# Conditioned multi-branch mixer block with a seven-product (Strassen-style) feed-forward layer

A Trainium2 kernel in Tile, and a series of changes to it. Each change is traced through the code, then its result is given.

The kernel modulates normalised tokens with adaptive scales and shifts, projects them into several branches (causal convolution, gating, pooling, short convolution), projects back, and runs a gated feed-forward layer. The operands of the large matmuls are split into a high and a low F32R part, and `mm3` adds three products in PSUM. PSUM is shared between six one-bank tiles of tag "ps" and one two-bank tile of tag "pc". SBUF tags circulate through the list `free` by `slot` and `drop`, and side work runs as generators that `step()` advances between matmul groups. The framework tracks reads and writes of each tile, places the waits, and gives a slot on only when all accesses of the earlier tile are done.

## The inputs

The reference program's inputs, by name, type and shape:

~~~text
x_prompt: float32 [1, 1024, 1024]
x_sample: float32 [8, 1, 1024]
c_prompt: float32 [1, 1024]
c_sample: float32 [8, 1024]
state_conv_a: float32 [1, 8, 30, 256]
state_pool_b: float32 [1, 8, 15, 256]
state_conv_d: float32 [1, 8, 2, 256]
w_ada: float32 [1, 1024, 6144]
b_ada: float32 [1, 6144]
g_pre_mix: float32 [1, 1024]
g_post_mix: float32 [1, 1024]
w_in: float32 [1, 1024, 2048]
conv_a_w: float32 [1, 31, 256]
conv_a_b: float32 [1, 256]
ln_a_g: float32 [1, 256]
ln_a_b: float32 [1, 256]
pool_w: float32 [1, 4, 64, 64]
pool_scale: float32 [1, 256]
ln_c_g: float32 [1, 256]
ln_c_b: float32 [1, 256]
sgu_w: float32 [1, 4, 128, 128]
sgu_b: float32 [1, 4, 128]
conv_d_w: float32 [1, 3, 256]
w_out: float32 [1, 1024, 1024]
g_pre_ffn: float32 [1, 1024]
g_post_ffn: float32 [1, 1024]
w_gate: float32 [1, 1024, 2816]
w_up: float32 [1, 1024, 2816]
w_down: float32 [1, 2816, 1024]
~~~

## The kernel

This version passes the check below. Parts that the changes do not touch are left out, as marked.

~~~python
import numpy as np
import concourse.bacc as bacc
import concourse.bass as bass
import concourse.tile as tile
from concourse import mybir
from concourse.bass_utils import run_bass_kernel_spmd
F32 = mybir.dt.float32
F32R = mybir.dt.float32r
I32 = mybir.dt.int32
AF = mybir.ActivationFunctionType
ALU = mybir.AluOpType
P = 128
D = 1024
KD = 8
SEQ = 1024
ND = 8
T = SEQ + ND
GW = 256
DFF = 2816
W = 344
NC = 3
NT = DFF // P
KH = NT // 2
CW = (256, 256, 260, 260)
CO = (0, 256, 512, 772)
CP = (256, 256, 260, 252)
CM = 260
G0 = 512
ORDER_GU = ("P1", "P6", "P5", "P7", "P2", "P3", "P4")
ORDER_DN = ("P1", "P6", "P7", "P4", "P5", "P3", "P2")
NP = 3
RMS_EPS = 1e-6
LN_EPS = 1e-5
VB, VGPRE, VGPOST, VGFFN, VGPF = 0, 48, 56, 64, 72
VCAW, VCAB, VLAG, VLAB, VPS, VCDW, VINVW, VEPS, VW00, VB0 = 80, 142, 144, 146, 148, 150, 156, 158, 159, 161
NV = 163
IN_ORDER = [2, 0, 3, 1]
def build(nc, tc, a, o, dr):
    from contextlib import ExitStack
    ctx = ExitStack()
    with ctx:
        const = ctx.enter_context(tc.tile_pool(name="const", bufs=1))
        big = ctx.enter_context(tc.tile_pool(name="big", bufs=1))
        sm = ctx.enter_context(tc.tile_pool(name="sm", bufs=2))
        pp = ctx.enter_context(tc.tile_pool(name="pp", bufs=1, space=bass.MemoryType.PSUM))
        def psum():
            return pp.tile([P, 512], F32, tag="ps", name="ps", bufs=6)
        def psum_two():
            return pp.tile([P, 1024], F32, tag="pc", name="pc", bufs=1)
        def psum_eight():
            two = psum_two()
            return [psum() for _ in range(3)] + [two[:, :512]] + [psum() for _ in range(3)] + [two[:, 512:]]
        tagof, keep, rings = {}, [], {}
        def bt(shape, dt, tag, name):
            t = big.tile(shape, dt, tag=tag, name=name)
            tagof[id(t)] = tag
            keep.append(t)
            return t
        def ring(nm, n=3):
            i = rings.get(nm, 0)
            rings[nm] = (i + 1) % n
            return f"{nm}{i}"
        free = []
        wrs = ["wr0", "wr1", "wr2"]
        def slot(shape, name, dt=F32):
            return bt(shape, dt, free.pop(0), name)
        def drop(*tiles):
            for t in tiles:
                free.append(tagof.pop(id(t)))
        def load(shape, src, name, tag=None):
            t = const.tile(shape, F32, name=name, tag=tag or name)
            nc.sync.dma_start(out=t, in_=src)
            return t
        sides = []
        def step():
            for g in list(sides):
                if next(g, "end") == "end":
                    sides.remove(g)
        def drain(g):
            if g in sides:
                sides.remove(g)
            for _ in g:
                pass
        def put(dst, src, n=2):
            def g():
                for _ in range(n):
                    yield
                nc.sync.dma_start(out=dst, in_=src)
            sides.append(g())
        cs = sm.tile([P, KD, 32], F32, tag="tmp", name="cs", bufs=4)
        nc.sync.dma_start(out=cs, in_=a["c"])
        xk = [big.tile([P, T], F32, tag=f"y{k}", name=f"x{k}") for k in range(KD)]
        def x_load(part):
            for k in range(KD):
                if part == 0:
                    nc.sync.dma_start(out=xk[k][:, 0:2 * W], in_=a["xa"][k])
                else:
                    nc.sync.dma_start(out=xk[k][:, 2 * W:T], in_=a["xb"][k])
# ... lines 99 to 101 left out
        ones = const.tile([P, P], F32, name="ones")
        nc.vector.memset(ones, 1.0)
        def v(i, n=1):
            return vec[:, i:i + n]
        def fetch(src, kt, n):
            raw = bt([P, kt, n], F32, wrs.pop(0), "wr")
            nc.sync.dma_start(out=raw, in_=src)
            return raw
# ... lines 110 to 120 left out
        def add_weights(src, kt=KD, n=P, tags=None, lo_eng=None):
            stream.append((src, kt, n, tags, lo_eng))
        def w_fetch():
            if stream:
                e = stream.pop(0)
                inflight.append((fetch(*e[:3]), e))
# ... lines 127 to 135 left out
        def w_next():
            if inflight or stream:
                w_split()
            w_fetch()
        def w_take():
            if not ready:
                w_next()
            return ready.pop(0)
        def mm3(out, w, x, start, stop, more=False):
            (wh, wl), (xh, xl) = w, x
            nc.tensor.matmul(out, wh, xh, start=start, stop=False, skip_group_check=more)
            nc.tensor.matmul(out, wh, xl, start=False, stop=False, skip_group_check=more)
            nc.tensor.matmul(out, wl, xh, start=False, stop=stop, skip_group_check=more)
        def cols(c):
            return slice(W * c, W * c + W)
        def npc(c):
            return W if c < 2 else W - ND
        DS = slice(W - ND, W)
        sig = sm.tile([P, KD, 32], F32, tag="tmp", name="csig", bufs=4)
        nc.scalar.activation(out=sig, in_=cs, func=AF.Sigmoid)
        csil = const.tile([P, KD, 32], F32, tag="q3", name="csil")
        nc.vector.tensor_tensor(out=csil, in0=cs, in1=sig, op=ALU.mult)
        mod = const.tile([P, 12, 4, 9], F32, name="mod")
        gmul = {}
        for nm in ("g1", "gt1", "g2", "gt2"):
            gmul[nm] = const.tile([P, KD, 9], F32, name=nm)
        def ada_fetch(s, q, start=False):
            if start:
                t = big.tile([P, 2, 4, P], F32, tag=("y8", "y9", "y11", "y13")[q] if s % 2 else f"t{q}", name="adas")
            else:
                t = bt([P, 2, 4, P], F32, wrs.pop(0), "wr")
            nc.sync.dma_start(out=t, in_=a["wada"][s, q])
            return t
        def ada_mm(acc, q, piece):
            for kk in range(2):
                k = 2 * q + kk
                for g in range(4):
                    nc.tensor.matmul(acc[32 * g:32 * g + 32, :P], csil[:, k, :], piece[:, kk, g, :], start=(k == 0), stop=(k == KD - 1))
        def ada_evac(acc, eng):
            st = sm.tile([P, P], F32, tag="ada", name="ada", bufs=1)
            (eng.copy if eng is nc.scalar else eng.tensor_copy)(out=st, in_=acc[:, :P])
            return st
        def ada_turn(st):
            tp = psum()
            nc.tensor.transpose(tp[:, :P], st, ident)
            return tp
        def ada_finish(s, st, tp=None):
            tp = tp or ada_turn(st)
            tv = tp[:, :P].rearrange("p (g r) -> p g r", g=4)[:, :, 0:9]
            nc.vector.tensor_tensor(out=mod[:, s], in0=tv, in1=v(VB + 4 * s, 4)[:, :, None].to_broadcast([P, 4, 9]), op=ALU.add)
            if s < 4:
                t0 = 2 * s
                nc.vector.scalar_tensor_tensor(out=gmul["g1"][:, t0:t0 + 2], in0=mod[:, s, 2:4], scalar=1.0,
                                               in1=v(VGPRE + t0, 2)[:, :, None].to_broadcast([P, 2, 9]), op0=ALU.add, op1=ALU.mult)
            else:
                t = s - 4
                nc.gpsimd.tensor_scalar(out=gmul["gt1"][:, t], in0=mod[:, s, 0], scalar1=v(VGPOST + t), scalar2=None, op0=ALU.mult)
                nc.gpsimd.tensor_scalar(out=gmul["g2"][:, t], in0=mod[:, s, 2], scalar1=1.0, scalar2=v(VGFFN + t),
                                        op0=ALU.add, op1=ALU.mult)
                nc.gpsimd.tensor_scalar(out=gmul["gt2"][:, t], in0=mod[:, s, 3], scalar1=v(VGPF + t), scalar2=None, op0=ALU.mult)
# ... lines 196 to 212 left out
        def sh1(k):
            return mod[:, k // 2, k % 2]
        def sh2(k):
            return mod[:, 4 + k, 1]
        def newton(vv, y, t, p, out):
# ... lines 218 to 226 left out
        def newton_step(vv, y, t, out):
            nc.vector.tensor_tensor(out=t, in0=y, in1=y, op=ALU.mult)
            nc.vector.scalar_tensor_tensor(out=t, in0=vv, scalar=-0.5, in1=t, op0=ALU.mult, op1=ALU.mult)
            nc.vector.scalar_tensor_tensor(out=out, in0=t, scalar=1.5, in1=y, op0=ALU.add, op1=ALU.mult)
        def small_rsqrt(src, n, out, scale, eps):
            m = src.shape[0]
            vv = sm.tile([P, 9], F32, tag="nv", name="nv")[:m, :n]
            y = sm.tile([P, 9], F32, tag="ny", name="ny")[:m, :n]
            t = sm.tile([P, 9], F32, tag="nt", name="nt")[:m, :n]
            p = sm.tile([P, 9], F32, tag="np", name="np")[:m, :n]
            nc.vector.tensor_scalar(out=vv, in0=src, scalar1=scale, scalar2=eps, op0=ALU.mult, op1=ALU.add)
            newton(vv, y, t, p, out)
        def wide_r(S, tag, W=W, root=True):
            ps = psum()
            nc.tensor.matmul(ps[:, :W], ones, S, start=True, stop=True)
            y = sm.tile([P, W], F32, tag="nw1", name="nw1", bufs=1)
            t = sm.tile([P, W], F32, tag="nw2", name="nw2", bufs=1)
            r = vv = const.tile([P, W], F32, tag=tag, name="r")
# ... lines 245 to 249 left out
            else:
                p = sm.tile([P, W], F32, tag="tmp", name="nw3", bufs=4)[:, :W]
# ... lines 252 to 254 left out
        def compact_r(S, n, out):
            nb = -(-n // P)
            offs = [min(P * b, n - P) for b in range(nb)]
            m9 = sm.tile([P, 9], F32, tag="ns", name="ns")
# ... lines 259 to 265 left out
            r9 = sm.tile([P, 9], F32, tag="nr", name="nr")
            small_rsqrt(m9[:, :nb], nb, r9[:, :nb], 1.0 / D, RMS_EPS)
            yield
            for b0 in range(0, nb, 4):
                ps = psum()
                w0 = 0
                for b in range(b0, min(b0 + 4, nb)):
                    dg = sm.tile([P, P], F32, tag="dg", name="dg")
# ... lines 274 to 280 left out
        def w0_fetch(q):
            w0[q] = fetch(a["w_first"][q], 2, 4 * P)
        def w0_split(q, lo_eng=None):
            hi = lo = None
            if q == 3:
                hi = big.tile([P, 2, 4 * P], F32R, tag="y14", name="w0h")
                lo = big.tile([P, 2, 4 * P], F32R, tag="y15", name="w0l")
            w0[q] = split(w0[q], 2, 4 * P, hi, lo, lo_eng=lo_eng)
        def first_w(j):
            return lambda k: tuple(t[:, k % 2, P * j:P * j + P] for t in w0[k // 2])
        for j, n in enumerate(IN_ORDER):
            w_in[n] = first_w(j)
        def tile_w(w):
            return lambda k: (w[0][:, k], w[1][:, k])
        rx = big.tile([P, 2 * W], F32, tag="y12", name="rx")
        Sx = big.tile([P, 2 * W], F32, tag="y10", name="Sx")
        def x_stat(S, cl, sq_tile, eng):
            for k in range(KD):
                if k == 0:
# ... lines 300 to 304 left out
        def rx_out(dst):
            return lambda ps, t0, n: nc.scalar.copy(out=dst[:, t0:t0 + n], in_=ps[:, :n])
        st_pieces = {}
        def next_slice(s):
            w0_fetch(s)
            for q in range(4):
                st_pieces[s, q] = ada_fetch(s, q, True)
        next_slice(0)
        x_stat(Sx, slice(0, 2 * W), lambda k: big.tile([P, 2 * W], F32, tag=f"y{13 if k % 2 else 11}", name="sqx"), nc.vector)
        comp = compact_r(Sx, 2 * W, rx_out(rx))
        next(comp)
        hh = [big.tile([P, T], F32R, tag=f"h{k}", name=f"hh{k}") for k in range(KD)]
        hl = [big.tile([P, T], F32R, tag=f"h{8 + k}", name=f"hl{k}") for k in range(KD)]
        yt = {}
        def modulate(src, G, S, r, hi, lo, k, c):
            for _ in modulate_steps(src, G, S, r, hi, lo, k, c):
                pass
        def modulate_steps(src, G, S, r, hi, lo, k, c):
            n0 = npc(c)
            tmp = sm.tile([P, W], F32, tag="tmp", name="tmp", bufs=4)
# ... lines 325 to 330 left out
            if c == 2:
                td = sm.tile([P, ND], F32, tag="td", name="td", bufs=2)
# ... lines 333 to 345 left out
        def hx(k, c):
            return hh[k][:, cols(c)], hl[k][:, cols(c)]
        def h_tiles(k2, c):
            gs = [h_tile(k, c) for k in k2]
            for g in gs:
                next(g)
            for g in gs:
                next(g, None)
        def h_tile(k, c):
            return modulate_steps(xk[k][:, cols(c)], gmul["g1"], sh1, rx[:, cols(c)] if c < 2 else rx2, hh[k][:, cols(c)], hl[k][:, cols(c)], k, c)
        def ks(s):
            return 2 * s, 2 * s + 1
        acc = psum()
        for q in range(4):
            ada_mm(acc, q, st_pieces.pop((0, q)))
        w0_split(0)
        st = ada_evac(acc, nc.scalar)
        next_slice(1)
        next(comp)
# ... lines 365 to 367 left out
        ada_finish(0, st, tp)
        for c in range(2):
            h_tiles(ks(0), c)
        two = psum_two()
        for key, bank in zip(accs, [psum() for _ in range(5)] + [two[:, :512], two[:, 512:]]):
            first[key] = bank
        for s in range(4):
            for j, (n, c) in enumerate(accs):
                for k in ks(s):
                    mm3(first[n, c][:, :W], w_in[n](k), hx(k, c), k == 0, k == KD - 1)
                if s == 2 and j == 5:
                    Sx2 = sm.tile([P, W], F32, tag="nw1", name="Sx2", bufs=1)
                    x_stat(Sx2, slice(2 * W, T), lambda k: sm.tile([P, W], F32, tag="tmp", name="sqx", bufs=4), nc.vector)
                    rx2 = const.tile([P, W], F32, tag="p3", name="rx2")
# ... lines 382 to 384 left out
                if s < 3:
                    if j == 0:
                        w0_split(s + 1)
                        acc = psum()
                    for q in ((0, 1, 2, 3), (0, 1, 2), (0, 1, 2))[s] if j == 1 else (3,) if j == 3 and s else ():
                        ada_mm(acc, q, st_pieces.pop((s + 1, q)))
                    if j == (3 if s else 1):
                        st = ada_evac(acc, nc.scalar)
                    if j == (4 if s else 2):
                        ada_finish(s + 1, st)
# ... lines 395 to 413 left out
        def ytiles(k, th, tl):
            yt[k] = (bt([P, 2, G0], F32R, th, f"ya{k}"), bt([P, 2, T - G0], F32R, tl, f"yb{k}"))
        def y_parts(k, t0, t1):
            for g, (b0, b1) in enumerate(((0, G0), (G0, T))):
                s0, s1 = max(t0, b0), min(t1, b1)
                if s0 < s1:
                    yield yt[k][g][:, 0, s0 - b0:s1 - b0], yt[k][g][:, 1, s0 - b0:s1 - b0], slice(s0 - t0, s1 - t0)
        def y_split(k, src, tk, lo_eng=None):
            for hi, lo, s in y_parts(k, tk.start, tk.stop):
                nc.scalar.copy(out=hi, in_=src[:, s])
                (lo_eng or nc.vector).tensor_tensor(out=lo, in0=src[:, s], in1=hi.bitcast(F32), op=ALU.subtract)
        za, ca = {}, {}
        state = {}
        sg = {}
        def a_start(i):
            za[i] = big.tile([P, 30 + SEQ], F32, tag=f"y{12 + i}", name=f"za{i}")
            nc.gpsimd.memset(za[i][:, 0:30], 0.0)
            sg[i] = big.tile([P, T], F32, tag=f"t{i}", name="sg")
        def gate(i):
            def fn(ps, c):
                nc.scalar.activation(out=sg[i][:, cols(c)], in_=ps[:, :W], func=AF.Sigmoid)
            return fn
        def value(i):
            def fn(ps, c):
                n0 = npc(c)
                nc.vector.tensor_tensor(out=za[i][:, 30 + W * c:30 + W * c + n0], in0=ps[:, :n0], in1=sg[i][:, W * c:W * c + n0], op=ALU.mult)
                if c == 2:
                    nc.vector.tensor_tensor(out=sta[:, i, :, 30], in0=ps[:, DS], in1=sg[i][:, SEQ:T], op=ALU.mult)
            return fn
        def conv_a(per):
            for i in range(2):
                ca[i] = big.tile([P, T], F32, tag=f"y{14 + i}", name=f"ca{i}")
                acc = psum_two()
                nc.vector.tensor_scalar(out=acc, in0=za[i][:, 0:SEQ], scalar1=v(VCAW + 31 * i), scalar2=v(VCAB + i),
                                        op0=ALU.mult, op1=ALU.add)
                for j in range(1, 31):
                    nc.vector.scalar_tensor_tensor(out=acc if j < 30 else ca[i][:, :SEQ], in0=za[i][:, j:j + SEQ],
                                                   scalar=v(VCAW + 31 * i + j), in1=acc, op0=ALU.mult, op1=ALU.add)
                    if (j - 1) % per[i] == per[i] - 1:
                        yield
                nc.sync.dma_start(out=o["nap"][:, i], in_=za[i][:, SEQ:SEQ + 30])
            nc.sync.dma_start(out=o["nas"], in_=sta[:, :, :, 1:31])
            for i in range(2):
                t = sm.tile([P, ND, 31], F32, tag="nrm", name="cad", bufs=4)
                nc.gpsimd.tensor_tensor(out=t, in0=sta[:, i], in1=v(VCAW + 31 * i, 31)[:, None, :].to_broadcast([P, ND, 31]), op=ALU.mult)
                nc.vector.tensor_reduce(out=ca[i][:, SEQ:T], in_=t, axis=mybir.AxisListType.X, op=ALU.add)
                nc.vector.tensor_scalar(out=ca[i][:, SEQ:T], in0=ca[i][:, SEQ:T], scalar1=v(VCAB + i), scalar2=None, op0=ALU.add)
            yield
            for i in range(2):
                ytiles(i, f"y{12 + i}", f"t{4 + i}")
            nrm = ln_a((0, 1, 2, 3))
            yield from pause(3)
            ln_a_back((0, 1, 2, 3), nrm)
            state["a0"] = True
            yield
            nrm = ln_a((4, 5, 6, 7))
            yield from pause(3)
            ln_a_back((4, 5, 6, 7), nrm)
            yield
            nrm = ln_a((8,))
            yield from pause(5)
            ln_a_back((8,), nrm)
        def pause(n):
            for _ in range(n):
                yield
        def ln_a(grp):
            ng = len(grp)
            m = P if grp[0] < 8 else ND
            mv = sm.tile([P, 4, 2], F32, tag="mv", name="mv")
            rs = sm.tile([P, 4], F32, tag="rs", name="rs")
# ... lines 484 to 491 left out
            for j, b in enumerate(grp):
                st = sm.tile([P, 6], F32, tag="bst", name="bst")
# ... lines 494 to 497 left out
            for j, b in enumerate(grp):
                nr = sm.tile([P, GW], F32, tag="nrm", name="nrm", bufs=4)
# ... lines 500 to 516 left out
        def c_start():
            for j in range(2):
                vn[j] = big.tile([P, 4, GW], F32, tag=f"t{2 + j}", name=f"vn{j}")
        def v_units(wv):
            for grp in ((0, 1, 2, 3), (4,), (5, 6, 7), (8,)):
                ng = len(grp)
                m = P if grp[0] < 8 else ND
                mv = sm.tile([P, 4, 2], F32, tag="mv", name="mv")
                rs = sm.tile([P, 4], F32, tag="rs", name="rs")
                pss = []
                for j, b in enumerate(grp):
# ... lines 528 to 535 left out
                    st = sm.tile([P, 6], F32, tag="bst", name="bst")
# ... lines 537 to 540 left out
                for j, b in enumerate(grp):
                    if b == 8:
                        vds[0] = sm.tile([P, GW], F32, tag="nrm", name="vd", bufs=4)[:ND]
# ... lines 544 to 547 left out
        def uu(i):
            def fn(ps, c):
                if c == 0:
                    cu[i] = big.tile([P, T], F32, tag=f"t{i}", name=f"cu{i}")
                nc.scalar.copy(out=cu[i][:, cols(c)], in_=ps[:, :W])
            return fn
        def sgu(i):
            ytiles(4 + i, f"y{8 + 2 * i}", f"y{9 + 2 * i}")
            for hb in range(2):
# ... lines 557 to 562 left out
                t = const.tile([P, 4, P], F32, tag="p3", name="sgt")
# ... lines 564 to 566 left out
                if hb == 1:
                    ps = psum()
                    nc.tensor.transpose(ps[:, :ND], vds[0][:, P * i:P * i + P], ident[:ND, :ND])
                    td = sm.tile([P, ND], F32, tag="td", name="td", bufs=2)
# ... lines 571 to 575 left out
        def bb(i):
            def fn(ps, c):
                if c == 0:
                    zb[i] = big.tile([P, 16 + SEQ], F32, tag="y3" if i else "y0", name="z")
# ... lines 580 to 585 left out
        def pool(i):
            z = zb[i]
            put(o["nbp"][:, i], z[:, SEQ + 1:SEQ + 16], 1)
            sa = big.tile([P, 16 + SEQ], F32, tag="y1", name="sa")
            sb = big.tile([P, 16 + SEQ], F32, tag="t0" if i else "y2", name="sb")
# ... lines 591 to 604 left out
            sd = sm.tile([P, ND], F32, tag="td", name="td", bufs=2)
# ... lines 606 to 608 left out
            t16 = sm.tile([P, 16], F32, tag="t16", name="t16")
# ... lines 610 to 625 left out
        def dc(i):
            def fn(ps, c):
                if c == 0:
                    zd[i] = big.tile([P, 2 + SEQ], F32, tag="t3" if i else "t1", name="zd")
# ... lines 630 to 635 left out
        def dh(i):
            def fn(ps, c):
                n0 = npc(c)
                sl = zd[i][:, 2 + W * c:2 + W * c + n0]
                nc.vector.tensor_tensor(out=sl, in0=ps[:, :n0], in1=sl, op=ALU.mult)
                if c == 2:
                    nc.vector.tensor_tensor(out=std[:, i, :, 2], in0=ps[:, DS], in1=std[:, i, :, 2], op=ALU.mult)
            return fn
        def conv_d(i):
            cd[i] = big.tile([P, T], F32, tag="t0" if i else "t2", name="cd")
# ... lines 646 to 653 left out
        def db(i):
            def fn(ps, c):
                if c == 0:
                    ytiles(6 + i, f"y{2 * i}", f"y{2 * i + 1}")
                sl = cd[i][:, cols(c)]
                nc.vector.tensor_tensor(out=sl, in0=ps[:, :W], in1=sl, op=ALU.mult)
                y_split(6 + i, sl, cols(c))
            return fn
# ... lines 662 to 701 left out
        for idx, (n, fn) in enumerate(order):
# ... lines 703 to 708 left out
            for c in range(NC):
# ... lines 710 to 716 left out
                elif c == 0:
                    w_split()
                    if n == 10:
                        w_split()
                elif c == 1:
                    w_fetch()
            if n in (6, 7):
                sides.append(sgu(n - 6))
            if n in (4, 5):
                sides.append(pools[n - 4])
            if n in (14, 15):
                sides.append(conv_d(n - 14))
        while "a0" not in state:
            step()
        wo = []
        def wo_tile(n):
            while len(wo) <= n:
                wo.append(w_take())
            return wo[n]
        V = nc.vector
        BL = (("P1", "P2"), ("B12", "P3"))
        def room(n):
            while len(free) < n:
                yield
        def compact(S, w, wait=4):
            offs = [min(P * b, w - P) for b in range(-(-w // P))]
            nb = len(offs)
            m9 = sm.tile([P, 9], F32, tag="ns", name="ns")
            ps = psum()
            for b, t0 in enumerate(offs):
                nc.tensor.matmul(ps[:, P * b:P * b + P], S[:, t0:t0 + P], ones, start=True, stop=True)
            V.tensor_copy(out=m9[:, :nb], in_=ps[:, :P * nb].rearrange("p (b j) -> p b j", j=P)[:, :, 0])
            r9 = sm.tile([P, 9], F32, tag="nr", name="nr")
            small_rsqrt(m9[:, :nb], nb, r9[:, :nb], 1.0 / D, RMS_EPS)
            dg = sm.tile([P, 3, P], F32, tag="tmp", name="dg", bufs=4)
            for b in range(nb):
                V.tensor_scalar(out=dg[:, b], in0=ident, scalar1=r9[:, b:b + 1], scalar2=None, op0=ALU.mult)
            yield from pause(wait)
            ps = psum()
            for b, t0 in enumerate(offs):
                skip = P * b - t0
                nc.tensor.matmul(ps[:, t0 + skip:t0 + P], ones, dg[:, b, skip:], start=True, stop=True)
            return ps
        def sq_tile(Q, src, n):
            nc.scalar.activation(out=Q[:, n if n < 2 else 2 + n % 2], in_=src, func=AF.Square)
        def sq_add(Q, n, eng):
            if n % 2 and n > 1:
                eng.tensor_tensor(out=Q[:, 0:2], in0=Q[:, 0:2], in1=Q[:, 2:4], op=ALU.add)
            if n == KD - 1:
                eng.tensor_tensor(out=Q[:, 0], in0=Q[:, 0], in1=Q[:, 1], op=ALU.add)
        def squares(Q, halves, eng, each=1):
            for n2 in range(4):
                nc.scalar.activation(out=Q[:, 0:2] if n2 == 0 else Q[:, 2:4], in_=halves[n2 // 2][:, 2 * (n2 % 2):2 * (n2 % 2) + 2], func=AF.Square)
                sq_add(Q, 2 * n2 + 1, eng)
                yield from pause(each)
        def times_r(out, x, r, w):
            V.tensor_tensor(out=out, in0=x, in1=r[:, None, :w].to_broadcast([P, 4, w]), op=ALU.mult)
        hB, TB = {}, {}
        def split_t(g, p, src, eng):
            yield from room(2)
            w = src.shape[-1]
            hi, lo = slot([P, 4, w], f"th{p}", F32R), slot([P, 4, w], f"tl{p}", F32R)
            nc.scalar.copy(out=hi, in_=src)
            yield
            yield
            eng.tensor_tensor(out=lo, in0=src, in1=hi.bitcast(F32), op=ALU.subtract)
            TB[g, p] = (hi, lo)
        def norm(c, m, Q):
            g, j, w, n0 = c // 2, c % 2, CW[c], CP[c]
            last = c == 3
            yield from room(2)
            x = [slot([P, 4, w], "xt") for _ in range(2)]
            for i in range(2):
                nc.sync.dma_start(out=x[i], in_=a[f"xg{g}"][j, :, 4 * i:4 * i + 4])
            yield from pause(2 if last else 4)
            r = yield from compact(Q[:, 0], w)
            for i in range(2):
                times_r(m[i], m[i], r, w)
                (V if last and i else nc.gpsimd).tensor_tensor(out=m[i], in0=m[i], in1=x[i], op=ALU.add)
                yield
            drop(*x)
            yield
            yield from squares(Q, m, V)
            for i in range(2):
                nc.sync.dma_start(out=dr["x", c, i], in_=m[i])
            yield from pause(3 if last else 6)
            r = yield from compact(Q[:, 0], w)
            drop(Q)
            yield from room(2)
            h = hB[c] = [slot([P, 4, w], f"h{c}") for _ in range(2)]
            for i in range(2):
                times_r(h[i], m[i], r, w)
                for n in range(4):
                    k = 4 * i + n
                    nc.scalar.activation(out=h[i][:, n, :n0], in_=h[i][:, n, :n0], func=AF.Identity, scale=gmul["g2"][:, k, 0:1], bias=sh2(k)[:, 0:1])
                if last:
                    hd = h[i][:, :, n0:]
                    nc.gpsimd.tensor_tensor(out=hd, in0=hd, in1=gmul["g2"][:, 4 * i:4 * i + 4, 1:9], op=ALU.mult)
                    nc.gpsimd.tensor_tensor(out=hd, in0=hd, in1=mod[:, 4 + 4 * i:8 + 4 * i, 1, 1:9], op=ALU.add)
                yield
            drop(*m)
            for i in range(2):
                yield from split_t(g, BL[j][i], h[i], nc.gpsimd if i else V)
        def t_sums(g):
            (b11, b21), (b12, b22) = hB.pop(2 * g), hB.pop(2 * g + 1)
            yield from room(1)
            t1 = slot([P, 4, CW[2 * g]], "t1")
            V.tensor_tensor(out=t1, in0=b12, in1=b11, op=ALU.subtract)
            yield
            V.tensor_tensor(out=b11, in0=b22, in1=t1, op=ALU.subtract)
            yield from split_t(g, "P6", b11, nc.gpsimd)
            yield from split_t(g, "P5", t1, V)
            drop(t1)
            V.tensor_tensor(out=b12, in0=b22, in1=b12, op=ALU.subtract)
            drop(b22)
# ... lines 832 to 839 left out
        MS = [m for k in range(KH) for m in (k, k + KH)]
        SB, PB, raws = {}, {}, {}
        def s_fetch(m):
            yield from room(2)
            raws[m] = [slot([P, 2, 4 * P], "wraw") for _ in range(2)]
            for t, nm in zip(raws[m], ("w_gate", "w_up")):
                nc.sync.dma_start(out=t.rearrange("p b (k n) -> p (b k) n", n=P), in_=a[nm][m])
        def split_s(name, src, eng):
            yield from room(1)
            t = slot([P, 2, 4 * P], name, F32R)
            nc.scalar.copy(out=t[:, 0], in_=src)
            eng.tensor_tensor(out=t[:, 1], in0=src, in1=t[:, 0].bitcast(F32), op=ALU.subtract)
            return t
# ... lines 853 to 862 left out
        def s_build(i):
# ... lines 864 to 868 left out
            s1, s2, s3, s4 = (const.tile([P, 4 * P], F32, tag=f"p{q}", name="ssum") for q in range(4))
            def first(p, src, eng):
                SB[m, p] = yield from split_s(f"s{p}", src, eng)
                yield from pause(2)
# ... lines 873 to 887 left out
        KO = (4, 5, 2, 3, 6, 7, 0, 1)
        free.extend(["t0", "t1", "t2", "t3", "h0", "h1", "h14", "h15"])
        w_next()
        for c in range(4):
# ... lines 892 to 897 left out
            Q = slot([P, 4, w], "sq")
            held = {}
            def out_mm(n, part):
                if n not in held:
                    held[n] = psum()
                o0 = (c % 2) * w
                for i, k in list(enumerate(KO))[part]:
                    x = yt[k][c // 2]
                    mm3(held[n][:, :w], tile_w(wo_tile(n))(k), (x[:, 0, o0:o0 + w], x[:, 1, o0:o0 + w]), i == 0, i == KD - 1)
            for n in range(KD):
                if c == 0 and n == 0:
# ... lines 909 to 911 left out
                    out_mm(0, slice(6, KD))
                elif c == 0 and n == 1:
                    out_mm(1, slice(6, KD))
                else:
# ... lines 916 to 918 left out
                step()
                ps = held.pop(n)
                if c == 0:
                    w_next()
                sq_tile(Q, ps[:, :w], n)
                G = gmul["gt1"]
                nc.scalar.mul(out=m[n // 4][:, n % 4, :n0], in_=ps[:, :n0], mul=G[:, n, 0:1])
                if c == 3:
                    V.tensor_tensor(out=m[n // 4][:, n % 4, n0:], in0=ps[:, n0:w], in1=G[:, n, 1:9], op=ALU.mult)
                    drop(*wo[n])
                sq_add(Q, n, V if c == 3 else nc.gpsimd)
            if c % 2:
                drop(*(yt[k][c // 2] for k in range(KD)))
            sides.append(norm(c, m, Q))
            if c == 2:
                def builders():
                    yield from pause(6)
                    for i in range(NP):
                        yield from plain_build(i)
                sides.append(builders())
        ev, at = {}, {}
        def act_tile(m):
            if m not in at:
                at[m] = slot([P, 2, 2, CM], "act")
                nc.gpsimd.memset(at[m][:, :, 0, CW[0]:], 0.0)
            return at[m]
        def wait_for(*keys):
            for d, k in keys:
                while k not in d:
                    step()
        def plain_unit(m, c):
# ... lines 950 to 955 left out
            for r in range(2):
# ... lines 957 to 962 left out
                if r == 0:
                    sg = sm.tile([P, CM], F32, tag="nrm", name="sg", bufs=4)[:, :w]
                    nc.scalar.activation(out=sg, in_=bank[0][:, :w], func=AF.Silu)
            V.tensor_tensor(out=t[:, j, g, :w], in0=bank[1][:, :w], in1=sg, op=ALU.mult)
        def gu_mm(bank, m, p, g, start):
            s, (th, tl) = SB[m, p], TB[g, p]
            for k in range(4):
                mm3(bank[:, :CW[2 * g]], (s[:, 0, P * k:P * k + P], s[:, 1, P * k:P * k + P]), (th[:, k], tl[:, k]), start and k == 0, k == 3, not start)
        def gu_unit(m, p, g):
            w = CW[2 * g]
            if p == "P1":
                ev[m, g] = e = {}
                e["s1"] = sm.tile([P, CM], F32, tag="nrm", name="s1", bufs=4)[:, :w]
                e["u2"] = sm.tile([P, W], F32, tag="tmp", name="u2", bufs=4)[:, :w]
                e["u3"] = const.tile([P, CM], F32, tag=f"q{g}", name="u3")[:, :w]
                e["sg"] = const.tile([P, CM], F32, tag=f"q{2 + g}", name="sg")[:, :w]
# ... lines 979 to 1003 left out
        def pair_store(k):
            t0, t1 = at.pop(k), at.pop(k + KH)
            yield
            nc.sync.dma_start(out=dr["a", k], in_=t0[:, 0])
            nc.sync.dma_start(out=dr["b", k], in_=t1)
            yield from room(2)
            ts = [slot([P, 2, 2, CM], "tsum") for _ in range(2)]
            f2 = lambda x: x.rearrange("p g n -> p (g n)")
            B11, B12, B21, B22 = f2(t0[:, 0]), f2(t0[:, 1]), f2(t1[:, 0]), f2(t1[:, 1])
            T1, T2, T3, T4 = f2(ts[0][:, 0]), f2(ts[0][:, 1]), f2(ts[1][:, 0]), f2(ts[1][:, 1])
            for out, x, y in ((T1, B12, B11), (T2, B22, T1), (T3, B22, B12), (T4, B21, T2)):
                V.tensor_tensor(out=out, in0=x, in1=y, op=ALU.subtract)
                yield
                yield
            drop(t0, t1)
            for i in range(2):
                nc.sync.dma_start(out=dr["t", k][:, 2 * i:2 * i + 2], in_=ts[i])
            drop(*ts)
            stored.add(k)
            yield from down_sums(k)
# ... lines 1024 to 1038 left out
        def sums():
            for g, key in ((0, (1, "P2")), (1, (1, "P3"))):
                while key not in TB:
                    yield
                yield from t_sums(g)
        steps = [(p, k) for p in ORDER_DN for k in range(KH)]
        raw, S2, T2 = {}, {}, {}
        SSRC = {"P6": 1, "P7": 2, "P5": 0, "P3": 3}
        TSRC = {"P1": ("a", None), "P6": ("t", 1), "P7": ("t", 2), "P4": ("t", 3), "P5": ("t", 0), "P3": ("b", 1), "P2": ("b", 0)}
# ... lines 1048 to 1066 left out
        def d_low(i):
            k, x, s, t = part.pop(i)
            V.tensor_tensor(out=t[:, 1], in0=x[:, 1], in1=t[:, 0].bitcast(F32), op=ALU.subtract)
            (V if k % 2 else nc.gpsimd).tensor_tensor(out=s[:, 1], in0=x[:, 0, :512], in1=s[:, 0].bitcast(F32), op=ALU.subtract)
            drop(x)
            S2[i], T2[i] = s, t
        def d_mm(bank, i, mp, g, start, stop, more=False):
            s, t, w = S2[i], T2[i], CW[2 * g]
            mm3(bank[:, :w], (s[:, 0, P * mp:P * mp + P], s[:, 1, P * mp:P * mp + P]), (t[:, 0, CM * g:CM * g + w], t[:, 1, CM * g:CM * g + w]), start, stop, more)
# ... lines 1076 to 1110 left out
        for i in range(NP, NT):
            m = MS[i]
            last = i + 1 == NT
            while not free:
                step()
            act_tile(m)
            if last:
                sides.append(fd)
            for j, p in enumerate(ORDER_GU):
                for g in range(2):
                    wait_for((SB, (m, p)), (TB, (g, p)))
                    gu_unit(m, p, g)
                    if j == 0 and g == 0 and not last:
                        sides.append(s_build(i + 1))
                    if last:
                        drop(*TB.pop((g, p)))
                    step()
                drop(SB.pop((m, p)))
            if m >= KH:
                sides.append(pair_store(m - KH))
        C = {}
        GT = gmul["gt2"]
        def final(c, lo, hi, wait, ends=False):
            w, n0 = CW[c], CP[c]
            yield from room(3)
            x1 = [slot([P, 4, w], "x1") for _ in range(2)]
            for i in range(2):
                nc.sync.dma_start(out=x1[i], in_=dr["x", c, i])
            Q = slot([P, 4, w], "sq")
            yield from squares(Q, (lo, hi), V, 0)
            for i, t in enumerate((lo, hi)):
                for n in range(4):
                    nc.scalar.mul(out=t[:, n, :n0], in_=t[:, n, :n0], mul=GT[:, 4 * i + n, 0:1])
                if c == 3:
                    nc.gpsimd.tensor_tensor(out=t[:, :, n0:], in0=t[:, :, n0:], in1=GT[:, 4 * i:4 * i + 4, 1:9], op=ALU.mult)
            yield from pause(wait)
            r = yield from compact(Q[:, 0], w, 3)
            drop(Q)
            for i, t in enumerate((lo, hi)):
                times_r(t, t, r, w)
                yield
                nc.gpsimd.tensor_tensor(out=x1[i], in0=x1[i], in1=t, op=ALU.add)
            yield
            for i in range(2):
                yield
                nc.sync.dma_start(out=o[f"y{c // 2}"][c % 2, i], in_=x1[i])
            drop(*x1, lo, hi)
        BANK = {"P1": "X", "P6": "Y", "P7": "Y", "P4": "Y", "P5": "W", "P3": "W"}
        for p in ORDER_DN[:-1]:
            first = p in ("P1", "P6", "P5")
            if first:
                banks = psum_eight()
            nm = {"P1": "s1", "P6": "u2", "P7": "u3", "P4": "c21", "P5": "u3", "P3": "u2"}[p]
            for k in range(KH):
                i = now[0]
                while i not in S2:
                    step()
                for u in range(8):
                    g, q = u // 4, u % 4
                    w = CW[2 * g]
                    d_mm(banks[u], i, q, g, first and k == 0, k == KH - 1, not first)
                    if k == KH - 1:
                        if q == 0 and p in ("P1", "P6", "P7", "P4"):
                            while not free:
                                step()
                            C[nm, g] = slot([P, 4, w], nm)
                        ps, dst = banks[u][:, :w], C[nm, g][:, q]
                        if p == "P1":
                            if q % 2:
# ... lines 1180 to 1182 left out
                        else:
                            V.tensor_tensor(out=dst, in0=ps, in1=dst if p in ("P5", "P3") else C["s1", g][:, q], op=ALU.add)
                    if u == 3:
                        now[0] = i
                        step()
                now[0] = i + 1
                drop(S2.pop(i), T2.pop(i))
                step()
            if p == "P4":
                LEAD[0] = 14
        sides.append(final(3, C["u2", 1], C["u3", 1], 5))
        base = now[0]
        banks = [psum() for _ in range(4)]
        for k in range(KH):
            while base + k not in S2:
                step()
            w = CW[2]
            for q in range(4):
                d_mm(banks[q], base + k, q, 1, k == 0, k == KH - 1)
                if k == KH - 1:
                    V.tensor_tensor(out=C["s1", 1][:, q], in0=banks[q][:, :w], in1=C["s1", 1][:, q], op=ALU.add)
            if k == 3:
                sides.append(final(1, C["u2", 0], C["u3", 0], 6))
            step()
        sides.append(final(2, C["s1", 1], C["c21", 1], 3))
        w = CW[0]
        while len(free) < 3:
            step()
        x1 = [slot([P, 4, w], "x1") for _ in range(2)]
        for i in range(2):
            nc.sync.dma_start(out=x1[i], in_=dr["x", 0, i])
        Q = slot([P, 4, w], "sq")
        c21 = C["c21", 0]
        for q in range(4):
            ps = psum()
            for k in range(KH):
                d_mm(ps, base + k, q, 0, k == 0, k == KH - 1)
                if k in (3, 7):
                    step()
            s1 = C["s1", 0][:, q]
            V.tensor_tensor(out=s1, in0=ps[:, :w], in1=s1, op=ALU.add)
            if q == 0:
                for n in range(4):
                    sq_tile(Q, c21[:, n], n)
                    sq_add(Q, n, nc.gpsimd)
                    nc.scalar.mul(out=c21[:, n], in_=c21[:, n], mul=GT[:, 4 + n, 0:1])
            sq_tile(Q, s1, 4 + q)
            sq_add(Q, 4 + q, V)
            nc.scalar.mul(out=s1, in_=s1, mul=GT[:, q, 0:1])
            if q < 3:
                step()
        while sides:
            step()
        r = None
        gen = compact(Q[:, 0], w, 0)
        try:
            while True:
                next(gen)
        except StopIteration as e:
            r = e.value
        fl = (C["s1", 0], c21)
        for i in (1, 0):
            for j in range(2):
# ... lines 1246 to 1296 left out
    def st(nm, n):
        s = np.zeros((P, 2, ND, n), np.float32)
        s[..., :n - 1] = f(nm)[0].reshape(ND, n - 1, 2, P).transpose(3, 2, 0, 1)
        return s
# ... lines 1301 to 1308 left out
OUTS = {"y0": (2, 2, P, 4, CW[0]), "y1": (2, 2, P, 4, CW[2]), "nap": (P, 2, 30), "nbp": (P, 2, 15), "ndp": (P, 2, 2), "nas": (P, 2, ND, 30),
        "nbs": (P, 2, ND, 15), "nds": (P, 2, ND, 2), "nv": (ND, GW)}
def kernel(**inputs):
    arrays = _layout(inputs)
    nc = bacc.Bacc("TRN2", target_bir_lowering=False, num_devices=1, dynamic_dma_scratch_size=1024)
    a = {k: nc.dram_tensor(f"in_{k}", w.shape, F32, kind="ExternalInput").ap() for k, w in arrays.items()}
    o = {k: nc.dram_tensor(f"out_{k}", s, F32, kind="ExternalOutput").ap() for k, s in OUTS.items()}
    dr = {}
    for c in range(4):
        for i in range(2):
            dr["x", c, i] = nc.dram_tensor(f"x1_{c}_{i}", (P, 4, CW[c]), F32, kind="Internal").ap()
    for k in range(KH):
        dr["a", k] = nc.dram_tensor(f"a_{k}", (P, 2, CM), F32, kind="Internal").ap()
        dr["s", k] = nc.dram_tensor(f"s_{k}", (P, 4, 4 * P), F32, kind="Internal").ap()
        dr["b", k] = nc.dram_tensor(f"b_{k}", (P, 2, 2, CM), F32, kind="Internal").ap()
        dr["t", k] = nc.dram_tensor(f"t_{k}", (P, 4, 2, CM), F32, kind="Internal").ap()
# ... lines 1325 to 1334 left out
~~~

## The check

Each version is built for the chip and then run in the instruction-level simulator with its race detector on. The run must end, and the outputs must be finite and agree with the reference within bounds. A version can fail by a data race (a PSUM bank conflict among them), a semaphore race, a deadlock, NaN or inf, wrong values, a read of memory that it has not written, or a refusal by the build. The simulator fills memory that was never written with NaN and refuses most reads of bytes that still belong to an earlier tile. Tile gives a tile its slot at its first write; tiles of one tag take their slots in the order in which the code first writes them, while other ready work may be reordered; a deadlock over slots is found when the kernel is built.

## Change 1, to the kernel above

~~~diff
--- before.py
+++ after.py
@@ -1159,7 +1159,7 @@
         for p in ORDER_DN[:-1]:
             first = p in ("P1", "P6", "P5")
             if first:
-                banks = psum_eight()
+                banks = [psum() for _ in range(8)]
             nm = {"P1": "s1", "P6": "u2", "P7": "u3", "P4": "c21", "P5": "u3", "P3": "u2"}[p]
             for k in range(KH):
                 i = now[0]
~~~

The change takes the eight accumulators of the down-projection passes from eight `psum()` calls of tag "ps" in place of `psum_eight()`, which drew six from "ps" and two halves of the `psum_two()` tile. Two things are to be checked: whether all eight `banks` can hold a slot at once until their evacuation at `k == KH - 1`, and whether each bank's accumulation group keeps its own PSUM bank.

`psum()` asks for tag "ps" with `bufs=6`. In the pass for "P1", `d_mm(banks[u], ...)` runs `u` from 0 to 7 inside `for k in range(KH)`. All eight banks therefore get their first write at k = 0, and each is evacuated only under `if k == KH - 1`, at k = 10. `banks[0]` to `banks[5]` take the six slots. The first `mm3` of `banks[6]` finds none.

`S2[i]` and `T2[i]` are read by all eight `d_mm` calls. `drop(S2.pop(i), T2.pop(i))` hands their tags on. The next `slot` tile of such a tag, for a later step or for `C["s1", g]`, waits until the matmuls of `banks[6]` and `banks[7]` have read the old tile. So `banks[6]` waits for an evacuation, the evacuation for later tiles, and those for `banks[6]`.

Bank sharing is no fault: a `[P, 512]` F32 tile is 2 KiB, one whole bank. The two banks of tag "pc" stand idle, but "ps" cannot draw on them.

Verdict: it deadlocks.

Result: the version deadlocked.

~~~text
DeadlockException: Deadlock detected!
Tile ps_9821 (needed by I-9841, InstMatmult from kernel.py::146) is waiting for a slot of tag 'ps' (without tag= or offset=, a tile's tag is its name) of pool 'pp' (bufs=6); all of that tag's slots are held by ps_9815, ps_9816, ps_9817, ps_9818, ps_9819, ps_9820.
Tile dt_10123 (needed by I-10124, InstTensorCopy from kernel.py::1064) is waiting for a slot of tag 'h2' of pool 'big' (bufs=1); all of that tag's slots are held by dt_9567.
Tile draw_10141 (needed by I-10142, InstDMACopy from kernel.py::1055) is waiting for a slot of tag 'h15' of pool 'big' (bufs=1); all of that tag's slots are held by ds_9594.
If the tiles on a line above must be live at the same time, raise bufs= for their tag or give some of them another tag.
  line 1325, in kernel: with tile.TileContext(nc) as tc:
~~~

## Change 2, to the kernel above

~~~diff
--- before.py
+++ after.py
@@ -42,14 +42,9 @@
         const = ctx.enter_context(tc.tile_pool(name="const", bufs=1))
         big = ctx.enter_context(tc.tile_pool(name="big", bufs=1))
         sm = ctx.enter_context(tc.tile_pool(name="sm", bufs=2))
-        pp = ctx.enter_context(tc.tile_pool(name="pp", bufs=1, space=bass.MemoryType.PSUM))
+        pp = ctx.enter_context(tc.tile_pool(name="pp", bufs=8, space=bass.MemoryType.PSUM))
         def psum():
-            return pp.tile([P, 512], F32, tag="ps", name="ps", bufs=6)
-        def psum_two():
-            return pp.tile([P, 1024], F32, tag="pc", name="pc", bufs=1)
-        def psum_eight():
-            two = psum_two()
-            return [psum() for _ in range(3)] + [two[:, :512]] + [psum() for _ in range(3)] + [two[:, 512:]]
+            return pp.tile([P, 512], F32, tag="ps", name="ps")
         tagof, keep, rings = {}, [], {}
         def bt(shape, dt, tag, name):
             t = big.tile(shape, dt, tag=tag, name=name)
@@ -368,9 +363,8 @@
         ada_finish(0, st, tp)
         for c in range(2):
             h_tiles(ks(0), c)
-        two = psum_two()
-        for key, bank in zip(accs, [psum() for _ in range(5)] + [two[:, :512], two[:, 512:]]):
-            first[key] = bank
+        for key in accs:
+            first[key] = psum()
         for s in range(4):
             for j, (n, c) in enumerate(accs):
                 for k in ks(s):
@@ -442,13 +436,12 @@
             return fn
         def conv_a(per):
             for i in range(2):
-                ca[i] = big.tile([P, T], F32, tag=f"y{14 + i}", name=f"ca{i}")
-                acc = psum_two()
-                nc.vector.tensor_scalar(out=acc, in0=za[i][:, 0:SEQ], scalar1=v(VCAW + 31 * i), scalar2=v(VCAB + i),
+                acc = ca[i] = big.tile([P, T], F32, tag=f"y{14 + i}", name=f"ca{i}")
+                nc.vector.tensor_scalar(out=acc[:, :SEQ], in0=za[i][:, 0:SEQ], scalar1=v(VCAW + 31 * i), scalar2=v(VCAB + i),
                                         op0=ALU.mult, op1=ALU.add)
                 for j in range(1, 31):
-                    nc.vector.scalar_tensor_tensor(out=acc if j < 30 else ca[i][:, :SEQ], in0=za[i][:, j:j + SEQ],
-                                                   scalar=v(VCAW + 31 * i + j), in1=acc, op0=ALU.mult, op1=ALU.add)
+                    nc.vector.scalar_tensor_tensor(out=acc[:, :SEQ], in0=za[i][:, j:j + SEQ], scalar=v(VCAW + 31 * i + j),
+                                                   in1=acc[:, :SEQ], op0=ALU.mult, op1=ALU.add)
                     if (j - 1) % per[i] == per[i] - 1:
                         yield
                 nc.sync.dma_start(out=o["nap"][:, i], in_=za[i][:, SEQ:SEQ + 30])
@@ -788,7 +781,7 @@
             x = [slot([P, 4, w], "xt") for _ in range(2)]
             for i in range(2):
                 nc.sync.dma_start(out=x[i], in_=a[f"xg{g}"][j, :, 4 * i:4 * i + 4])
-            yield from pause(2 if last else 4)
+            yield from pause(3)
             r = yield from compact(Q[:, 0], w)
             for i in range(2):
                 times_r(m[i], m[i], r, w)
@@ -1159,7 +1152,7 @@
         for p in ORDER_DN[:-1]:
             first = p in ("P1", "P6", "P5")
             if first:
-                banks = psum_eight()
+                banks = [psum() for _ in range(8)]
             nm = {"P1": "s1", "P6": "u2", "P7": "u3", "P4": "c21", "P5": "u3", "P3": "u2"}[p]
             for k in range(KH):
                 i = now[0]
~~~

The change turns PSUM into eight one-bank buffers under tag "ps", accumulates `conv_a` in `ca[i]` in SBUF, and makes the first pause in `norm` three steps. Two things are to be checked: whether the seven `first` banks leave a slot for `acc` and the other `psum()` tiles written while they are held, and whether the earlier tiles of "y14" and "y15" are finished with when `ca[i]` is first written.

The pool now has `bufs=8` tiles of `[P, 512]` F32, 2 KiB each. The Trainium skill's page "PSUM — Partial Sum Buffer" counts eight such banks per partition. `first` holds seven through the `s` loop. `acc` is copied to SBUF by `ada_evac` before `ada_finish` asks `ada_turn` for a tile, and the `mod` write is the last reader of that one. They use the eighth slot in turn. The code before the change also left one, six less five.

`w0h` and `w0l` are the earlier tiles of "y14" and "y15". Once split, their readers are the k = 6 and 7 matmuls through `w_in[n]` for `IN_ORDER`. Those feed `gate` and `value`, which write `sg` and `za`; none reads `ca`. The first tap of `conv_a` reads `za[i]`, so every wait points from the tap to the matmuls.

In the down projection, eight `banks` fill eight slots, where six and two halves did before, and each set is evacuated before the next is written. `pause(3)` moves where `compact` and the rest of that `norm` are issued; each `drop` there still follows the last access of its tile.

Verdict: it passes the check.

Result: the version passed the check.

## Change 3, on top of change 2

This one passes the check and is taken as given; a later change starts from it.

~~~diff
--- before.py
+++ after.py
@@ -731,7 +731,7 @@
         def room(n):
             while len(free) < n:
                 yield
-        def compact(S, w, wait=4):
+        def compact(S, w, wait=3):
             offs = [min(P * b, w - P) for b in range(-(-w // P))]
             nb = len(offs)
             m9 = sm.tile([P, 9], F32, tag="ns", name="ns")
@@ -792,7 +792,7 @@
             yield from squares(Q, m, V)
             for i in range(2):
                 nc.sync.dma_start(out=dr["x", c, i], in_=m[i])
-            yield from pause(3 if last else 6)
+            yield from pause(4)
             r = yield from compact(Q[:, 0], w)
             drop(Q)
             yield from room(2)
@@ -801,7 +801,7 @@
                 times_r(h[i], m[i], r, w)
                 for n in range(4):
                     k = 4 * i + n
-                    nc.scalar.activation(out=h[i][:, n, :n0], in_=h[i][:, n, :n0], func=AF.Identity, scale=gmul["g2"][:, k, 0:1], bias=sh2(k)[:, 0:1])
+                    V.tensor_scalar(out=h[i][:, n, :n0], in0=h[i][:, n, :n0], scalar1=gmul["g2"][:, k, 0:1], scalar2=sh2(k)[:, 0:1], op0=ALU.mult, op1=ALU.add)
                 if last:
                     hd = h[i][:, :, n0:]
                     nc.gpsimd.tensor_tensor(out=hd, in0=hd, in1=gmul["g2"][:, 4 * i:4 * i + 4, 1:9], op=ALU.mult)
@@ -915,8 +915,10 @@
                     w_next()
                 sq_tile(Q, ps[:, :w], n)
                 G = gmul["gt1"]
-                nc.scalar.mul(out=m[n // 4][:, n % 4, :n0], in_=ps[:, :n0], mul=G[:, n, 0:1])
-                if c == 3:
+                if c < 3:
+                    nc.scalar.mul(out=m[n // 4][:, n % 4], in_=ps[:, :w], mul=G[:, n, 0:1])
+                else:
+                    V.tensor_scalar(out=m[n // 4][:, n % 4, :n0], in0=ps[:, :n0], scalar1=G[:, n, 0:1], scalar2=None, op0=ALU.mult)
                     V.tensor_tensor(out=m[n // 4][:, n % 4, n0:], in0=ps[:, n0:w], in1=G[:, n, 1:9], op=ALU.mult)
                     drop(*wo[n])
                 sq_add(Q, n, V if c == 3 else nc.gpsimd)
@@ -1123,27 +1125,45 @@
                 sides.append(pair_store(m - KH))
         C = {}
         GT = gmul["gt2"]
-        def final(c, lo, hi, wait, ends=False):
-            w, n0 = CW[c], CP[c]
-            yield from room(3)
+        Qs = {}
+        def half(c, t, i):
+            n0 = CP[c]
+            if c not in Qs:
+                yield from room(1)
+                Q = Qs[c] = slot([P, 4, CW[c]], "sq")
+                nc.scalar.activation(out=Q, in_=t, func=AF.Square)
+                yield
+                yield
+                V.tensor_tensor(out=Q[:, 0:2], in0=Q[:, 0:2], in1=Q[:, 2:4], op=ALU.add)
+            else:
+                Q = Qs[c]
+                yield from room(1)
+                q = slot([P, 4, CW[c]], "sq")
+                nc.scalar.activation(out=q, in_=t, func=AF.Square)
+                V.tensor_tensor(out=q[:, 0:2], in0=q[:, 0:2], in1=q[:, 2:4], op=ALU.add)
+                V.tensor_tensor(out=Q[:, 0:2], in0=Q[:, 0:2], in1=q[:, 0:2], op=ALU.add)
+                V.tensor_tensor(out=Q[:, 0], in0=Q[:, 0], in1=Q[:, 1], op=ALU.add)
+                drop(q)
+            for n in range(4):
+                nc.scalar.mul(out=t[:, n, :n0], in_=t[:, n, :n0], mul=GT[:, 4 * i + n, 0:1])
+            if c == 3:
+                nc.gpsimd.tensor_tensor(out=t[:, :, n0:], in0=t[:, :, n0:], in1=GT[:, 4 * i:4 * i + 4, 1:9], op=ALU.mult)
+        def final(c, lo, hi, eng):
+            w = CW[c]
+            yield from room(2)
             x1 = [slot([P, 4, w], "x1") for _ in range(2)]
             for i in range(2):
                 nc.sync.dma_start(out=x1[i], in_=dr["x", c, i])
-            Q = slot([P, 4, w], "sq")
-            yield from squares(Q, (lo, hi), V, 0)
-            for i, t in enumerate((lo, hi)):
-                for n in range(4):
-                    nc.scalar.mul(out=t[:, n, :n0], in_=t[:, n, :n0], mul=GT[:, 4 * i + n, 0:1])
-                if c == 3:
-                    nc.gpsimd.tensor_tensor(out=t[:, :, n0:], in0=t[:, :, n0:], in1=GT[:, 4 * i:4 * i + 4, 1:9], op=ALU.mult)
-            yield from pause(wait)
+            yield from half(c, lo, 0)
+            yield from pause(3)
+            Q = Qs.pop(c)
             r = yield from compact(Q[:, 0], w, 3)
             drop(Q)
             for i, t in enumerate((lo, hi)):
                 times_r(t, t, r, w)
-                yield
-                nc.gpsimd.tensor_tensor(out=x1[i], in0=x1[i], in1=t, op=ALU.add)
-            yield
+                for b in range(2):
+                    eng.tensor_tensor(out=x1[i][:, 2 * b:2 * b + 2], in0=x1[i][:, 2 * b:2 * b + 2], in1=t[:, 2 * b:2 * b + 2], op=ALU.add)
+                yield
             for i in range(2):
                 yield
                 nc.sync.dma_start(out=o[f"y{c // 2}"][c % 2, i], in_=x1[i])
@@ -1182,8 +1202,11 @@
                 drop(S2.pop(i), T2.pop(i))
                 step()
             if p == "P4":
-                LEAD[0] = 14
-        sides.append(final(3, C["u2", 1], C["u3", 1], 5))
+                LEAD[0] = 13
+                sides.extend([half(0, C["c21", 0], 1), half(2, C["c21", 1], 1)])
+            elif p == "P5":
+                sides.extend([half(3, C["u3", 1], 1), half(1, C["u3", 0], 1)])
+        sides.append(final(3, C["u2", 1], C["u3", 1], nc.gpsimd))
         base = now[0]
         banks = [psum() for _ in range(4)]
         for k in range(KH):
@@ -1194,17 +1217,17 @@
                 d_mm(banks[q], base + k, q, 1, k == 0, k == KH - 1)
                 if k == KH - 1:
                     V.tensor_tensor(out=C["s1", 1][:, q], in0=banks[q][:, :w], in1=C["s1", 1][:, q], op=ALU.add)
-            if k == 3:
-                sides.append(final(1, C["u2", 0], C["u3", 0], 6))
+            if k == 2:
+                sides.append(final(1, C["u2", 0], C["u3", 0], nc.gpsimd))
             step()
-        sides.append(final(2, C["s1", 1], C["c21", 1], 3))
+        sides.append(final(2, C["s1", 1], C["c21", 1], V))
         w = CW[0]
-        while len(free) < 3:
+        while len(free) < 2:
             step()
         x1 = [slot([P, 4, w], "x1") for _ in range(2)]
         for i in range(2):
             nc.sync.dma_start(out=x1[i], in_=dr["x", 0, i])
-        Q = slot([P, 4, w], "sq")
+        Q = Qs[0]
         c21 = C["c21", 0]
         for q in range(4):
             ps = psum()
@@ -1214,11 +1237,6 @@
                     step()
             s1 = C["s1", 0][:, q]
             V.tensor_tensor(out=s1, in0=ps[:, :w], in1=s1, op=ALU.add)
-            if q == 0:
-                for n in range(4):
-                    sq_tile(Q, c21[:, n], n)
-                    sq_add(Q, n, nc.gpsimd)
-                    nc.scalar.mul(out=c21[:, n], in_=c21[:, n], mul=GT[:, 4 + n, 0:1])
             sq_tile(Q, s1, 4 + q)
             sq_add(Q, 4 + q, V)
             nc.scalar.mul(out=s1, in_=s1, mul=GT[:, q, 0:1])
~~~

## Change 4, on top of change 3

~~~diff
--- before.py
+++ after.py
@@ -915,10 +915,8 @@
                     w_next()
                 sq_tile(Q, ps[:, :w], n)
                 G = gmul["gt1"]
-                if c < 3:
-                    nc.scalar.mul(out=m[n // 4][:, n % 4], in_=ps[:, :w], mul=G[:, n, 0:1])
-                else:
-                    V.tensor_scalar(out=m[n // 4][:, n % 4, :n0], in0=ps[:, :n0], scalar1=G[:, n, 0:1], scalar2=None, op0=ALU.mult)
+                nc.scalar.mul(out=m[n // 4][:, n % 4, :n0], in_=ps[:, :n0], mul=G[:, n, 0:1])
+                if c == 3:
                     V.tensor_tensor(out=m[n // 4][:, n % 4, n0:], in0=ps[:, n0:w], in1=G[:, n, 1:9], op=ALU.mult)
                     drop(*wo[n])
                 sq_add(Q, n, V if c == 3 else nc.gpsimd)
~~~

The change scales the output-projection result by `gt1` with `nc.scalar.mul` over `:n0` for every `c`, replacing the full-width ScalarE form for `c < 3` and the VectorE form for `c == 3`. Two things are to be checked: whether the writes to `m[n // 4]` cover all `w` columns for each `c`, and whether the ScalarE and VectorE reads of `ps` finish before its slot is reused.

`CW = (256, 256, 260, 260)` and `CP = (256, 256, 260, 252)`. For `c` below 3 the two agree, so `[:, :n0]` is the whole of `w` columns and the ScalarE write is the full-width one it replaces. For `c == 3`, `nc.scalar.mul` writes columns 0 to 251 with `G[:, n, 0:1]`, and `V.tensor_tensor` writes columns 252 to 259 with the eight factors `G[:, n, 1:9]`. The two ranges are disjoint and make 260. The product by a `[P, 1]` factor is the one that `V.tensor_scalar` formed.

`ps` is read by the Square in `sq_tile`, by `nc.scalar.mul`, and for `c == 3` by `V.tensor_tensor`. The slot is released only when all of these have finished, so the first matmul of the next tile in that slot waits for both engines. The skill's page "PSUM — Partial Sum Buffer" forbids ScalarE and VectorE reads of one bank and quadrant at once. Both are accesses to one tile in one bank, and the tracking serialises such pairs. `norm` reads `m` through its tracked writes.

Verdict: it passes the check.

Result: the version passed the check.

## Change 5, on top of change 2

~~~diff
--- before.py
+++ after.py
@@ -731,7 +731,7 @@
         def room(n):
             while len(free) < n:
                 yield
-        def compact(S, w, wait=4):
+        def compact(S, w, wait=3):
             offs = [min(P * b, w - P) for b in range(-(-w // P))]
             nb = len(offs)
             m9 = sm.tile([P, 9], F32, tag="ns", name="ns")
@@ -781,7 +781,7 @@
             x = [slot([P, 4, w], "xt") for _ in range(2)]
             for i in range(2):
                 nc.sync.dma_start(out=x[i], in_=a[f"xg{g}"][j, :, 4 * i:4 * i + 4])
-            yield from pause(3)
+            yield from pause(2 if last else 4)
             r = yield from compact(Q[:, 0], w)
             for i in range(2):
                 times_r(m[i], m[i], r, w)
~~~

The change lowers the default `wait` of `compact` from 4 to 3 and makes the first pause in `norm` 2 steps for the last chunk and 4 otherwise. Two things are to be checked: whether `dg` of tag "tmp", held across the pause, can always get and release one of four slots, and whether the shifted `slot` and `drop` calls still leave `free` enough tags for every `room` to end.

`dg` is written before `yield from pause(wait)` in `compact` and read last by the matmuls after it. A `norm` runs its two `compact` calls one after the other, so it holds one `dg`. Four norms hold at most four, and tag "tmp" has `bufs=4`. `gu_unit` adds one `u2` per `g`. The first needs `TB[0, "P1"]`, which `norm(0)` sets after both its `compact` calls: one `u2` and three `dg`. The second needs `TB[1, "P1"]` from `norm(2)`: two and two. Four is never passed.

`free` starts with 8 tags. Chunks 0 and 1 take `m` and `Q`, three each, and `norm(0)` takes two for `x`: 8. The `drop` of `yt` after `c == 1` gives 8 back, which covers three for chunk 2 and two for `norm(1)`. `x` returns two per norm, `drop(*wo[n])` gives 16 during `c == 3`, and `yt` gives 8 more. The pauses change no count, and each `drop` follows the last access of its tile in the code, so a reused tag waits only for earlier code.

Verdict: it passes the check.

Result: the version passed the check.

## Change 6, to the kernel above

~~~diff
--- before.py
+++ after.py
@@ -368,9 +368,8 @@
         ada_finish(0, st, tp)
         for c in range(2):
             h_tiles(ks(0), c)
-        two = psum_two()
-        for key, bank in zip(accs, [psum() for _ in range(5)] + [two[:, :512], two[:, 512:]]):
-            first[key] = bank
+        for key in accs:
+            first[key] = psum()
         for s in range(4):
             for j, (n, c) in enumerate(accs):
                 for k in ks(s):
~~~

The change draws all seven `first` accumulators from `psum()`, replacing five from `psum()` and two halves of a `psum_two()` tile. Two things are to be checked: whether the seven banks, held across the `s` loop, can all get slots of tag "ps" with `bufs=6`, and whether `acc` and the `ada_turn` tile written inside that loop can also get a slot.

`psum()` has `bufs=6`, and `first` now asks for seven tiles of tag "ps". At s = 0 each of j = 0 to 6 makes the first write of its bank. `acc` (written at j = 1) and the `ada_turn` tile (at j = 2) come and go, since `ada_evac` and the `mod` write read them. Then the banks of j = 0 to 5 hold six slots, and the seventh waits at j = 6. A bank is complete only at `k == KD - 1`, k = 7, at s = 3, so none of the six can be released before that.

The six banks cannot get there. s = 2 multiplies `hx(k, c)` with k = 4 and 5, and `h_tile` needs `gmul["g1"]` and `sh1(k)` from `ada_finish(2, st)`. That reads the `acc` of s = 1, again tag "ps", first written after the seventh bank in the code, so it queues behind it. The circle is closed: the seventh bank waits for k = 7 on the six, they for `mod[:, 2]`, that for `acc`, and `acc` for the seventh bank.

Verdict: it deadlocks.

Result: the version deadlocked.

~~~text
DeadlockException: Deadlock detected!
Tile ps_286 (needed by I-402, InstMatmult from kernel.py::146) is waiting for a slot of tag 'ps' (without tag= or offset=, a tile's tag is its name) of pool 'pp' (bufs=6); all of that tag's slots are held by ps_280, ps_281, ps_282, ps_283, ps_284, ps_285.
Tile wr_887 (needed by I-888, InstDMACopy from kernel.py::108) is waiting for a slot of tag 'wr0' of pool 'big' (bufs=1); all of that tag's slots are held by wr_364.
If the tiles on a line above must be live at the same time, raise bufs= for their tag or give some of them another tag.
  line 1324, in kernel: with tile.TileContext(nc) as tc:
~~~
